# A change to a kernel

A Trainium2 kernel in raw Bass. Each change is traced through the code before it is run; then its result is given, and at the end why.

## The inputs

From the reference program:

~~~python
D_MODEL = 1024
BATCH = 1
SEQ = 256
DEPTH = 1
DEC_BATCH = 8
DEC_SEQ = 8
PAST_LEN = 2048
PAGE_SIZE = 128
MIX_WIDTH = D_MODEL
LRU_WIDTH = MIX_WIDTH // 2
SGU_WIDTH = MIX_WIDTH - LRU_WIDTH
HEAD_DIM = 64
LRU_HEADS = LRU_WIDTH // HEAD_DIM
SGU_HEADS = SGU_WIDTH // HEAD_DIM
N_OUT_GROUPS = MIX_WIDTH // HEAD_DIM
CHUNK = 128
CONV_WIDTH = 4
LRU_C = 8.0
IN_COLS = 2 * LRU_WIDTH + 2 * SGU_WIDTH
N_EXPERTS = 64
TOP_K = 8
EXPERT_DIM = D_MODEL // 4
SHARED_DIM = D_MODEL // 4
ROUTED_SCALE = 2.5
EPS = 1e-6
kernel_name = 'hymba_style_rglru_sgu_moe_adaln_step'
~~~

The reference program's inputs, by name, type and shape:

~~~text
x_prompt: float32 [1, 256, 1024]
x_sample: float32 [8, 8, 1024]
c_prompt: float32 [1, 1024]
c_sample: float32 [8, 1024]
state_lru_h: float32 [1, 8, 512]
state_conv: float32 [1, 8, 3, 512]
ada_w: float32 [1, 1024, 6144]
ada_b: float32 [1, 6144]
norm_mix_g: float32 [1, 1024]
norm_ffn_g: float32 [1, 1024]
w_in: float32 [1, 1024, 2048]
conv_w: float32 [1, 4, 512]
conv_b: float32 [1, 512]
gate_r_w: float32 [1, 8, 64, 64]
gate_r_b: float32 [1, 512]
gate_i_w: float32 [1, 8, 64, 64]
gate_i_b: float32 [1, 512]
lru_lambda: float32 [1, 512]
sgu_norm_g: float32 [1, 512]
sgu_w: float32 [1, 8, 128, 128]
sgu_b: float32 [1, 8, 128]
out_norm_g: float32 [1, 1024]
w_out: float32 [1, 1024, 1024]
router_w: float32 [1, 1024, 64]
router_bias: float32 [1, 64]
exp_w_gate: float32 [1, 64, 1024, 256]
exp_w_up: float32 [1, 64, 1024, 256]
exp_w_down: float32 [1, 64, 256, 1024]
shared_w_gate: float32 [1, 1024, 256]
shared_w_up: float32 [1, 1024, 256]
shared_w_down: float32 [1, 256, 1024]
final_norm_g: float32 [1024]
~~~

## The kernel

This version passes the check below. Parts that the changes do not touch are left out, as marked.

~~~python
from contextlib import ExitStack
import concourse.bass as bass
from concourse import mybir
F32 = mybir.dt.float32
U32 = mybir.dt.uint32
BF16 = mybir.dt.bfloat16
I32 = mybir.dt.int32
ALU = mybir.AluOpType
ACT = mybir.ActivationFunctionType
AX = mybir.AxisListType.X
P = 128
D = 1024
KT = D // P
NPR = 256
NB, NT = 8, 8
T = NPR + NB * NT
TILES = [(0, 128), (128, 128), (256, 64)]
# ... lines 18 to 21 left out
FE = 256
NSEQ = 9
# ... lines 24 to 26 left out
SLOTS = 4
# ... lines 28 to 32 left out
def build(nc, io):
    with ExitStack() as ctx:
        ctx.enter_context(nc.allow_non_contiguous_dma(reason="small transposed bias rows"))
        def sb(name, shape, dt=F32):
            return ctx.enter_context(nc.sbuf_tensor(name, shape, dt))
# ... lines 38 to 42 left out
        gu = [sb(f"gu{s}", [P, KT, 512]) for s in range(SLOTS)]
        dn = sb("dn", [P, SLOTS, 2 * D])
        x = sb("x", [P, 3, D])
        xn = sb("xn", [P, 3, D])
        xT = sb("xT", [P, KT, T])
        mb = sb("mb", [P, 2, 2, D])
        gmod = sb("gmod", [P, 2, D])
        gn = sb("gn", [P, D])
        sh = sb("sh", [P, 3, D])
        et = sb("et", [P, 7296])
        ident = sb("ident", [P, P])
# ... lines 54 to 67 stand in the diff
        idx = sb("idx", [P, U, 2], U32)
        pick_out = sb("pick_out", [P, U, 2, 2])
        hc = sb("hc", [P, CT, 36])
# ... lines 71 to 73 left out
        xc, rr, aa, ii, dd, ga = (lru(n) for n in range(6))
# ... lines 75 to 79 left out
        xap = part(CT * (SEG + NB * SS)).rearrange("p (c t) -> p c t", c=CT)
# ... lines 81 to 86 left out
        mods = part(12 * P).rearrange("p (j n) -> p j n", j=12)
# ... lines 88 to 113 left out
        up_s = hid_f[0:64, 0:FE]
# ... lines 115 to 123 left out
        top = mbf[:, 960:984].rearrange("p (t e) -> p t e", t=3)
        tg = mbf[:, 1440:1440 + 576].bitcast(BF16).rearrange("p (t e c m) -> p t e c m", t=3, c=2, m=3)
        gpart = mbf[:, 2048:2240].rearrange("p (t e) -> p t e", t=3)
# ... lines 127 to 139 stand in the diff
        ld_piece = [sem(f"ld_piece{i}") for i in range(SLOTS)]
        ld_gu = [sem(f"ld_gu{i}") for i in range(SLOTS)]
        ld_dn = [sem(f"ld_dn{i}") for i in range(SLOTS)]
        ld_shared_gu, ld_shared_dn = sem("ld_shared_gu"), sem("ld_shared_dn")
# ... lines 144 to 148 left out
        ada_p = io["ada_w"][0].rearrange("(p k) (j n) -> j p k n", k=KT, n=512)
        win_p = io["w_in"][0].rearrange("(p k) (j n) -> j p k n", k=KT, n=512)
        wout_p = io["w_out"][0].rearrange("(k p) (j n) -> j p k n", p=P, n=512)
        eg = io["exp_w_gate"][0].rearrange("e (p k) f -> e p k f", k=KT)
        eu = io["exp_w_up"][0].rearrange("e (p k) f -> e p k f", k=KT)
        ed = io["exp_w_down"][0].rearrange("e (p j) n -> e p (j n)", j=2)
        PIECES = ([("ada", j) for j in range(4)] + [("in", 0), ("ada", 4), ("ada", 5), ("in", 1), ("ada", 6), ("ada", 7),
# ... lines 156 to 158 left out
        SH_NO = NP
        E_NO = NP + 1
        SH_SLOT = SH_NO % SLOTS
        def used(n):
            if n == SH_NO:
                return s["sh_ready"], 3
            kind, j = PIECES[n]
            if kind == "ada":
                return s["mod_ready"], j + 1
            if kind == "in":
# ... lines 169 to 174 left out
        TP = {}
        for n in (["c"] + [f"x{t}{h}" for t in range(3) for h in range(2)] + ["ch", "w0", "w1", "ws"]
                  + [f"g{c}" for c in range(CT)] + ["s0", "s1", "s2", "y0", "y1", "y2", "hc"]
                  + [f"z{t}{h}" for t in range(3) for h in range(2)] + ["pos"]):
            TP[n] = len(TP)
        def tp_bank(n):
# ... lines 181 to 192 stand in the diff
        vrs = small[:, 9:12]
        s8 = small[:, 12:16]
        lam = chT[:, :, 39]
        sp = [small[:, 16 + 4 * n:20 + 4 * n] for n in range(8)]
        fss = small[:, 52:55]
        skipped = small[0:1, 16:16 + 2 * U]
        frs = small[:, 55:58]
# ... lines 200 to 203 left out
        def bc_view(b, n):
            return bank[b][0:n, :].rearrange("p (a j n) -> p a j n", a=2, j=2)
        block = ctx.enter_context(nc.Block())
        @block.sync
        def _(sync):
            sync.dma_start(crow[0:1, :], io["c_prompt"]).then_inc(s["ld_c"], 16)
            sync.dma_start(crow[1:NSEQ, :], io["c_sample"]).then_inc(s["ld_c"], 16)
            for n, (kind, j) in enumerate(PIECES):
                if n == 1:
                    bsrc = io["ada_b"].rearrange("o (j g n) -> o j g n", j=12, g=4)
                    for g in range(4):
                        sync.dma_start(adab[32 * g:32 * g + 32], bsrc[:, :, g, :].to_broadcast([32, 12, P])).then_inc(s["ld_adab"], 16)
                    sync.dma_start(x[:, 0:2, :], io["x_prompt"][0].rearrange("(t p) n -> p t n", p=P)).then_inc(s["ld_x"], 16)
                    sync.dma_start(x[0:64, 2, :], io["x_sample"].rearrange("b t n -> (b t) n")).then_inc(s["ld_x"], 16)
                if n == 3:
                    sync.dma_start(gn[:, :], io["norm_mix_g"].to_broadcast([P, D])).then_inc(s["ld_gn"], 16)
# ... lines 220 to 226 left out
                sync.dma_start(gu[n % SLOTS][:, :, :], src).then_inc(ld_piece[n % SLOTS], 16)
            sync.wait_ge(*used(SH_NO - SLOTS))
            for c, name in enumerate(("shared_w_gate", "shared_w_up")):
                sync.dma_start(gu[SH_SLOT][:, :, c * FE:(c + 1) * FE],
                               io[name][0].rearrange("(p k) f -> p k f", k=KT)).then_inc(ld_shared_gu, 16)
            def load_gu(r, i, u):
# ... lines 233 to 235 left out
                else:
                    sync.wait_ge(s["gu_done"], g - (SLOTS - 1))
                e = i * U + u
                sync.dma_start(gu[gslot(u)][:, :, 0:FE], eg[e]).then_inc(ld_gu[gslot(u)], 16)
                sync.dma_start(gu[gslot(u)][:, :, FE:2 * FE], eu[e]).then_inc(ld_gu[gslot(u)], 16)
# ... lines 241 to 281 left out
            for t, (t0, n) in enumerate(TILES):
                for b, dst in ((0, xn), (1, sh)):
                    sync.dma_start(dst[0:n, t, :], acc_rows[b][2 * t0:2 * (t0 + n), :].rearrange("(p h) n -> p (h n)", h=2)).then_inc(acc_back[t], 16)
            for t, (t0, n) in enumerate(TILES):
# ... lines 286 to 290 left out
            sync.wait_ge(s["v_out"], 16)
        @block.gpsimd
        def _(pool):
# ... lines 294 to 315 stand in the diff
            pool.tensor_tensor(sc1, sc1, xs_pre, ALU.mult).then_inc(s["pool_step"], 1)
            pool.wait_ge(s["pool_step"], 1)
            pool.tensor_tensor(xs_pre, xs_pre, sc1, ALU.add).then_inc(s["pool_step"], 1)
            pool.wait_ge(s["pool_step"], 2)
            pool.tensor_tensor(xn[0:64, 2, :].rearrange("t (k p) -> t p k", k=KT), xs_pre.rearrange("t (p k) -> t p k", k=KT),
                               mb[0:64, 0, 1, :].rearrange("t (p k) -> t p k", k=KT), ALU.add).then_inc(s["xn_done_s"], 1)
            pool.wait_ge(s["ld_sgu"], 16)
            pool.affine_select(out=wnat, in_=wnat, compare_op=ALU.is_ge, fill=0.0, base=0,
                               pattern=[[0, 8], [-1, P]], channel_multiplier=1).then_inc(s["msk"], 1)
            pool.wait_ge(s["ld_wsn"], 16 * NB)
            pool.affine_select(out=wsn[0:64, :, :], in_=wsn[0:64, :, :], compare_op=ALU.is_ge, fill=0.0, base=0,
                               pattern=[[0, 8], [-1, 64]], channel_multiplier=1).then_inc(s["msk"], 1)
            pool.wait_ge(s["v_done"], 3)
            pool.dma_start(io["v_sample"].rearrange("o b t n -> (o b t) n"), vv[0:64, 2, :]).then_inc(s["v_out"], 16)
# ... lines 330 to 333 left out
            pool.dma_start(io["conv_sample"].rearrange("o b j n -> (o b j) n"), hrow[12:36, :]).then_inc(s["out_small"], 16)
            pool.wait_ge(s["mix_free"], 1)
            pool.memset(et[:, 0:2048], 0.0).then_inc(s["xg_zero"], 1)
# ... lines 337 to 342 stand in the diff
            def is_full(r, i, u):
                return pool.value_load(cnt_i[0:1, bass.ds(i * U + u, 1)], min_val=0, max_val=T) > (r * ROUND + 64)
            def gather(r, i, u):
                e = r * NE + i * U + u
                full = is_full(r, i, u)
                pool.wait_ge(s["idx_ready"], e + 1)
                if not (isinstance(e, int) and e < 2):
                    pool.wait_ge(s["xt_ready"], e - 1)
# ... lines 351 to 404 left out
        def _(act):
# ... lines 406 to 425 left out
            def xT_back(name, t):
                t0, n = TILES[t]
                for h in range(2):
                    act.wait_ge(s["tp_ready"], TP[f"{name}{t}{h}"] + 1)
                    act.activation(xT[:, 4 * h:4 * h + 4, t0:t0 + n],
                                   tp_bank(f"{name}{t}{h}")[:, :].rearrange("p (k n) -> p k n", k=4)[:, :, 0:n], ACT.Copy).then_inc(s["tp_evac"], 1)
# ... lines 432 to 434 left out
            rows = [(0, io["state_conv"][0].rearrange("b j n -> (b j) n")), (24, io["state_lru_h"][0]), (32, io["conv_w"][0]),
# ... lines 436 to 453 left out
            act.dma_start(wrt[:, :, :], io["router_w"][0].rearrange("(p k) e -> p k e", k=KT)).then_inc(s["ld_router"], 16)
            act.dma_start(rbias[:, :], io["router_bias"].to_broadcast([P, NE])).then_inc(s["ld_router"], 16)
            act.wait_ge(s["softp"], 2)
            act.activation(sp[1], sp[1], ACT.Exp, scale=-1.0).then_inc(s["softp_exp"], 1)
            act.wait_ge(s["x_pre"], 3)
            act.dma_start(gn[:, :], io["norm_ffn_g"].to_broadcast([P, D])).then_inc(s["gn_ffn"], 16)
            def prj(kind, n):
                act.wait_ge(s["prj_ready"], prj_no[(kind, n)] + 1)
                return prj_bank((kind, n))
            act.wait_ge(s["conv_step"], 1)
            for c in range(CT):
                b = prj("xa", c)
                link(act.activation(xap[:, c, CW - 1:SEG], b[:, 0:NPR], ACT.Copy))
                act.activation(xap[:, c, SEG:].rearrange("p (b j) -> p b j", b=NB)[:, :, CW - 1:],
                               b[:, NPR:T].rearrange("p (b j) -> p b j", b=NB), ACT.Copy).then_inc(s["prj_evac"], 1)
# ... lines 469 to 471 left out
            for c in range(CT):
                act.activation(rr[:, c, :], prj("r", c)[:, 0:T], ACT.Sigmoid, bias=chT[:, c, 37:38]).then_inc(s["prj_evac"], 1)
            for c in range(CT):
                act.activation(ii[:, c, :], prj("i", c)[:, 0:T], ACT.Sigmoid, bias=chT[:, c, 38:39]).then_inc(s["prj_evac"], 1)
            for g in range(4):
                b = bc_view(4 + prj_no[("gm", g)] % 4, P)
                act.wait_ge(s["prj_ready"], prj_no[("gm", g)] + 1)
                act.activation(gmod_view(0, g), b[:, 0], ACT.Copy).then_inc(s["gm_in"], 1)
                act.activation(gmod_view(1, g), b[0:64, 1], ACT.Copy).then_inc(s["prj_evac"], 1)
# ... lines 481 to 488 left out
            act.activation(rr, rr, ACT.Sqrt).then_inc(s["lru_sqrt"], 1)
            act.wait_ge(s["xn_free"], 1)
            def gelu(kind, dst):
                for t, (t0, n) in enumerate(TILES):
                    b = prj(kind, t)
                    if t < 2:
                        act.activation(dst[:, t, :], b[:, :], ACT.Gelu_apprx_tanh).then_inc(s["prj_evac"], 1)
                    else:
                        act.activation(dst[0:64, 2, 0:FE], b[0:64, 0:FE], ACT.Gelu_apprx_tanh).then_inc(s["gelu_half"], 1)
                        act.activation(dst[0:64, 2, FE:W], b[64:P, 0:FE], ACT.Gelu_apprx_tanh).then_inc(s["prj_evac"], 1)
            gelu("v", vv)
            act.wait_ge(s["gelu_half"], 1)
            for t, (t0, n) in enumerate(TILES):
                act.wait_ge(s["prj_evac"], prj_no[("v", t)] + 1)
# ... lines 503 to 541 stand in the diff
                    act.activation(up_s, bank[4 + t][64:P, 0:FE], ACT.Copy).then_inc(s["up_moved"], 1)
                if t:
                    act.wait_ge(s["sh_hid"], t)
                act.activation(sgs[0:n, :], bank[4 + t][0:n, 0:FE], ACT.Silu).then_inc(s["sh_act"], 1)
            def shared_out(t):
                n = TILES[t][1]
                for c in range(2):
                    act.wait_ge(s["sh_down_ready"], min(2 * t + c, 4) + 1)
                    b = bank[5 + c][:, :] if t < 2 else bank[5][64 * c:64 * c + 64, :]
                    act.activation(sh[0:n, t, c * HALF:(c + 1) * HALF], b, ACT.Copy).then_inc(s["sh_evac"], 1)
            act.wait_ge(s["out_small"], 64)
            shared_out(0)
            def xt1(r, i, u):
                act.wait_ge(s["xt_ready"], r * NE + i * U + u + 1)
                act.activation(xt[:, 1].rearrange("p k h n -> p (k h n)"), bank[3][:, :], ACT.Copy).then_inc(s["xt1_evac"], 1)
            def gates(r, i, u):
                e = r * NE + i * U + u
                act.wait_ge(s["gu_done"], e + 1)
                if not (isinstance(e, int) and e == 0):
                    act.wait_ge(s["hid_ready"], e)
                act.activation(sg[0:64, :], bank[u % 2][0:64, :], ACT.Silu).then_inc(s["sg_evac"], 1)
                act.activation(up[0:64, :], bank[u % 2][64:P, :], ACT.Copy).then_inc(s["up_evac"], 1)
            def y1(r, i, u):
                e = r * NE + i * U + u
                act.wait_ge(s["y_ready"], e + 1)
                act.wait_ge(s["idx_ready"], e + 1)
                if not (isinstance(e, int) and e < 2):
                    act.wait_ge(scattered[1], 16 * e - 16)
                act.activation(yo[:, u % 2, 1, :], bank[6][:, :], ACT.Copy, scale=pick_out[:, u, 1, 1:2]).then_inc(s["y1_evac"], 1)
# ... lines 571 to 593 left out
            for t, (t0, n) in enumerate(TILES):
# ... lines 595 to 597 left out
                act.activation(frs[0:n, t:t + 1], frs[0:n, t:t + 1], ACT.Sqrt).then_inc(s["fin_rs"], 1)
        @block.tensor
        def _(pe):
            def tp_wait(n):
                if TP[n] >= 2:
                    pe.wait_ge(s["tp_evac"], TP[n] - 1)
# ... lines 604 to 617 left out
            def prj_wait(kind, n):
# ... lines 619 to 622 left out
            def channels(kind, j):
                w = piece("in", j)
                for c in range(CT):
                    b = prj_wait(kind, c)
                    for k in range(KT):
                        mm = pe.matmul(b[:, 0:T], w[:, k, c * P:(c + 1) * P], xT[:, k, :], start=(k == 0), stop=(k == KT - 1))
                    mm.then_inc(s["prj_ready"], 1)
            def tile_product(b, t, w, width, ks=range(KT)):
                t0, n = TILES[t]
                for k in ks:
                    if t < 2:
                        mm = pe.matmul(b[:, 0:width], xT[:, k, t0:t0 + n], w[:, k, :], start=(k == 0), stop=(k == KT - 1))
                    else:
                        for c in range(2):
                            mm = pe.matmul(b[64 * c:64 * c + 64, 0:width // 2], xT[:, k, t0:t0 + n],
                                           w[:, k, c * width // 2:(c + 1) * width // 2], start=(k == 0), stop=(k == KT - 1))
                return mm
            def tokens(kind, j):
                w = piece("in", j)
# ... lines 642 to 651 stand in the diff
            for k in range(KT):
                mm = pe.transpose(b[:, 32 * k:32 * k + NSEQ], crow[:, k::KT], ident[0:NSEQ, 0:NSEQ])
            mm.then_inc(s["tp_ready"], 1)
            pe.wait_ge(s["tp_evac"], 1)
            def keep_warm(n, b=4):
                for _ in range(n):
# ... lines 658 to 665 stand in the diff
                    pe.wait_ge(s["xn_done_s"], 1)
                else:
                    pe.wait_ge(s[done], t + 1)
                for h in range(2):
                    b = tp_wait(f"{name}{t}{h}")
# ... lines 671 to 684 stand in the diff
            channels("xa", 0)
            pe.wait_ge(s["ld_ch"], 16 * 8)
            b = tp_wait("ch")
            for c in range(CT):
                mm = pe.transpose(b[:, 41 * c:41 * c + 41], chrow[0:41, c * P:(c + 1) * P], ident[0:41, 0:41])
            mm.then_inc(s["tp_ready"], 1)
# ... lines 691 to 694 left out
            pe.wait_ge(s["ld_rg"], 64)
            pe.wait_ge(s["conv_done"], 1)
            for kind, wt in (("r", wr), ("i", wi)):
                for c in range(CT):
                    pe.matmul(prj_wait(kind, c)[:, 0:T], wt[:, c, :], xc[:, c, :], start=True, stop=True).then_inc(s["prj_ready"], 1)
            pe.wait_ge(s["msk"], 2)
            for h in range(2):
# ... lines 702 to 704 left out
                mm.then_inc(s["tp_ready"], 1)
# ... lines 706 to 708 left out
            mm.then_inc(s["tp_ready"], 1)
            pe.wait_ge(s["mod_evac"], 6)
            for g in range(4):
                b = 4 + prj_no[("gm", g)] % 4
                prj_wait("gm", g)
                spread(b, 0, g, 4, 6)
                spread(b, 1, g, 4, 6, FE).then_inc(s["prj_ready"], 1)
# ... lines 716 to 720 left out
            for c in range(CT):
                pe.matmul(tp_wait(f"g{c}")[:, 0:T], blk[:, :], dd[:, c, :], start=True, stop=True).then_inc(s["tp_ready"], 1)
            def spread_ffn(w, kind):
                for g in range(4):
                    prj_wait(kind, g)
# ... lines 726 to 735 stand in the diff
                for g in range(8):
                    w = wT[:, g, :] if t < 2 else wsT[0:64, g, :]
                    mm = pe.matmul(b[0:n, g * 64:(g + 1) * 64], w, vv[0:n, t, g * 64:(g + 1) * 64], start=True, stop=True)
                mm.then_inc(s["tp_ready"], 1)
# ... lines 740 to 743 left out
            def wout(t, ks):
                t0, n = TILES[t]
                for c in range(2):
                    b = bank[WO_BANK[2 * t + c]] if t < 2 else bank[WO_BANK[4]]
                    if t < 2:
                        for k in ks:
                            mm = pe.matmul(b[:, :], xT[:, k, t0:t0 + n], w[c][:, k, :], start=(k == 0), stop=(k == KT - 1))
                        if ks[-1] == KT - 1:
                            mm.then_inc(s["wout_ready"], 1)
                if t == 2:
                    for k in ks:
                        for c in range(2):
                            mm = pe.matmul(b[64 * c:64 * c + 64, :], xT[:, k, t0:t0 + n], w[c][:, k, :], start=(k == 0), stop=(k == KT - 1))
                    if ks[-1] == KT - 1:
                        mm.then_inc(s["wout_ready"], 1)
            for t in range(3):
                wout(t, range(4))
            pe.wait_ge(s["lru_h"], 2)
            def turn_y(t):
                n = TILES[t][1]
                pe.wait_ge(s["yb_step"], 7 * t + 7)
                b = tp_wait(f"y{t}")
# ... lines 766 to 771 stand in the diff
            wout(0, range(4, KT))
# ... lines 773 to 778 stand in the diff
            mm.then_inc(s["tp_ready"], 1)
            pe.wait_ge(s["tp_evac"], TP["y2"] + 1)
            wout(2, range(4, KT))
            def shared_gu(t):
                tile_product(bank[4 + t], t, gu[SH_SLOT], 2 * FE).then_inc(s["sh_ready"], 1)
            def logits(t):
                t0, n = TILES[t]
# ... lines 786 to 811 stand in the diff
            for t, (t0, n) in enumerate(TILES):
                for q in range(t + 1):
# ... lines 814 to 819 left out
            mm.then_inc(s["tp_ready"], 1)
            tile_product(bank[5], 1, gu[SH_SLOT], 2 * FE, range(4, KT)).then_inc(s["sh_ready"], 1)
            def pick(r, i, u):
                e = r * NE + i * U + u
                pe.wait_ge(s["sel_built"], e + 1)
                if isinstance(e, int) and e == 0:
                    pe.wait_ge(s["sc_done"], 3)
                else:
                    pe.wait_ge(s["gate_ready"], e)
# ... lines 829 to 833 left out
                mm.then_inc(s["sel_ready"], 1)
            def turn_x(r, i, u, full):
# ... lines 836 to 838 left out
                if isinstance(e, int) and e == 0:
                    pe.wait_ge(s["sc_done"], 3)
                    pe.wait_ge(s["tp_evac"], len(TP))
                else:
                    pe.wait_ge(s["xt0_evac"], e)
                    pe.wait_ge(s["xt1_evac"], e)
# ... lines 845 to 851 left out
                mm.then_inc(s["xt_ready"], 1)
            def gate_up(r, i, u, full):
                e = r * NE + i * U + u
                pe.wait_ge(ld_gu[gslot(u)], 8 * (e - u % SLOTS) + 32)
                pe.wait_ge(s["xt0_evac"], e + 1)
                pe.wait_ge(s["xt1_evac"], e + 1)
                if isinstance(e, int) and e < 2:
                    pe.wait_ge(s["gf_in"], 8)
# ... lines 860 to 925 left out
            def shared_down(t):
                t0, n = TILES[t]
                pe.wait_ge(s["sh_hid"], t + 1)
                if t:
                    pe.wait_ge(s["h_evac"], t)
                for j in range(2):
                    mm = pe.transpose(bank[4][:, j * P:j * P + n], shid[0:n, j * P:(j + 1) * P], ident[0:n, 0:n])
                mm.then_inc(s["h_ready"], 1)
# ... lines 934 to 939 left out
                pe.wait_ge(s["h_evac"], t + 1)
                def product(c, j):
                    dst = bank[5 + c][:, :] if t < 2 else bank[5][64 * c:64 * c + 64, :]
# ... lines 943 to 951 left out
                        mm = product(1, j)
                    mm.then_inc(s["sh_down_ready"], 1)
            def rounds(r):
                pick(r, 0, 0)
                if r == 0:
                    shared_gu(2)
                pick(r, 0, 1)
                if r == 0:
                    shared_down(0)
                turn_x(r, 0, 0, is_full(r, 0, 0))
# ... lines 962 to 974 left out
        def _(dve):
# ... lines 976 to 980 left out
            def tp_get(n):
                dve.wait_ge(s["tp_ready"], TP[n] + 1)
                return tp_bank(n)
            dve.memset(cT[:, :, :], 0.0).then_inc(s["cT_zero"], 1)
            dve.memset(wr, 0.0).then_inc(s["blk_zero"], 1)
            dve.memset(wi, 0.0).then_inc(s["blk_zero"], 1)
            dve.memset(wsn[0:64], 0.0).then_inc(s["blk_zero"], 1)
# ... lines 988 to 990 left out
            dve.memset(halfc[0:64, :], float(OOB)).then_inc(s["consts_v"], 1)
            dve.memset(halfc[64:P, :], float(OOB + 1)).then_inc(s["consts_v"], 1)
            dve.memset(blk[:, :], 0.0).then_inc(s["consts_v"], 1)
            dve.wait_ge(s["consts_v"], 3)
# ... lines 995 to 1000 stand in the diff
            dve.wait_ge(s["sumsq"], 3)
            for t, (t0, n) in enumerate(TILES):
                dve.tensor_scalar(rstd[0:n, t:t + 1], ssq[0:n, t:t + 1], 1.0 / D, EPS, ALU.mult, ALU.add).then_inc(s["rs_in"], 1)
            dve.wait_ge(s["rs_in"], 3)
            dve.memset(rstd[64:P, 2:3], 1.0).then_inc(dve_link, 1)
            nl[0] += 1
            dve.wait_ge(dve_link, nl[0])
            dve.reciprocal(rstd, rstd).then_inc(s["rs_in"], 1)
            def mod(j):
                dve.wait_ge(s["mod_ready"], j + 1)
                dve.tensor_tensor(mods[:, j, :], bank[j % 2][:, 0:P], adab[:, j, :], ALU.add).then_inc(s["mod_evac"], 1)
            dve.wait_ge(s["ld_adab"], 64)
# ... lines 1013 to 1016 left out
            dve.wait_ge(s["ld_gn"], 16)
            for t, (t0, n) in enumerate(TILES):
                dst = work[:, t * D:(t + 1) * D] if t < 2 else xs_pre
                dve.scalar_tensor_tensor(dst, x[0:n, t, :], rstd[0:n, t:t + 1], gn[0:n, :], ALU.mult, ALU.mult).then_inc(s["x_pre"], 1)
# ... lines 1021 to 1025 left out
            def normed(t, done, work):
# ... lines 1027 to 1029 left out
                dve.tensor_tensor(xn[0:n, t, :].rearrange("t (k p) -> t p k", k=KT), work[0:n, :].rearrange("t (p k) -> t p k", k=KT),
                                  mb[0:n, 0, w, :].rearrange("t (p k) -> t p k", k=KT), ALU.add).then_inc(s[done], 1)
# ... lines 1032 to 1036 left out
            for t in range(2):
                w = work[:, t * D:(t + 1) * D]
                link(dve.scalar_tensor_tensor(w, mb[:, 1, 0, :], 1.0, w, ALU.add, ALU.mult))
                dve.tensor_tensor(xn[:, t, :].rearrange("t (k p) -> t p k", k=KT), w.rearrange("t (p k) -> t p k", k=KT),
                                  mb[:, 0, 0, :].rearrange("t (p k) -> t p k", k=KT), ALU.add).then_inc(s["xn_done"], 1)
            dve.wait_ge(s["tp_evac"], TP["x21"] + 1)
            dve.memset(small[:, 60:61], 0.0).then_inc(s["xn_free"], 1)
            dve.tensor_copy(chT[:, :, :], tp_get("ch")[:, 0:41 * CT].rearrange("p (c r) -> p c r", c=CT)).then_inc(s["tp_evac"], 1)
# ... lines 1045 to 1087 left out
                dve.tensor_copy(wT[:, 4 * h:4 * h + 4, :], tp_get(f"w{h}")[:, :].rearrange("p (g q) -> p g q", g=4)).then_inc(s["tp_evac"], 1)
            dve.tensor_copy(wsT[0:64], tp_get("ws")[0:64, :].rearrange("p (g q) -> p g q", g=8)).then_inc(s["tp_evac"], 1)
            dve.wait_ge(s["expd"], 2 * CT)
            link(dve.tensor_tensor(ii, ii, xc, ALU.mult))
            dve.tensor_scalar(dd, rr, -1.0, 1.0, ALU.mult, ALU.add).then_inc(s["lru_den"], 1)
            dve.wait_ge(s["lru_den"], 1)
            dve.reciprocal(dd, dd).then_inc(s["lru_den"], 1)
            dve.wait_ge(s["lru_den"], 2)
            dve.scalar_tensor_tensor(rr, rr, -2.0, dd, ALU.mult, ALU.mult).then_inc(s["lru_den"], 1)
# ... lines 1097 to 1110 left out
            dve.tensor_copy(hc[:, :, 1:9], xc[:, :, NPR:].rearrange("p c (b j) -> p c b j", b=NB)[:, :, :, NT - 1]).then_inc(s["lru_h"], 1)
# ... lines 1112 to 1114 left out
            dve.tensor_tensor(dd, ga, ga, ALU.mult).then_inc(s["ya_sq"], 1)
            mod(8)
            mod(9)
            for c in range(CT):
                dve.tensor_scalar(dd[:, c, :], tp_get(f"g{c}")[:, 0:T], EPS, None, ALU.add).then_inc(s["tp_evac"], 1)
            dve.wait_ge(s["tp_evac"], TP[f"g{CT - 1}"] + 1)
            for c in range(4):
                dve.reciprocal(dd[:, c, :], dd[:, c, :]).then_inc(s["gms_eps"], 1)
            dve.memset(small[:, 61:62], 0.0).then_inc(s["gms_eps"], 1)
            dve.wait_ge(s["gv_sq"], 3)
            for t, (t0, n) in enumerate(TILES):
# ... lines 1126 to 1130 left out
            dve.wait_ge(s["ld_rows"], 16 * 11)
            for t, (t0, n) in enumerate(TILES):
                dve.scalar_tensor_tensor(vv[0:n, t, :], vv[0:n, t, :], vrs[0:n, t:t + 1], vg_row[0:n, :], ALU.mult, ALU.mult).then_inc(s["v_done"], 1)
            dve.wait_ge(s["gms_sqrt"], 1)
            link(dve.tensor_tensor(ga, ga, dd, ALU.mult))
            mod(10)
# ... lines 1137 to 1145 stand in the diff
                sq = wnat[0:n, 0:4, :].rearrange("p g q -> p (g q)")
                bs = (bsT if t < 2 else bsS)[0:n, :].rearrange("p (g o) -> p g o", o=1).to_broadcast([n, 8, 64])
                st = 7 * t
                uu = us[0:n, t, :]
                dve.tensor_tensor(v3(sq), v3(tp_get(f"s{t}")[0:n, :]), bs, ALU.add).then_inc(s["tp_evac"], 1)
                dve.wait_ge(s["tp_evac"], TP[f"s{t}"] + 1)
                dve.wait_ge(s["prj_evac"], prj_no[("u", t)] + 1)
                if t == 2:
                    dve.wait_ge(s["gelu_half"], 2)
# ... lines 1155 to 1158 left out
                gs = small[0:n, 16:24]
# ... lines 1160 to 1162 left out
                dve.wait_ge(s["yb_step"], st + 4)
                dve.tensor_tensor(uu, uu, og_row[0:n, :], ALU.mult).then_inc(s["yb_step"], 1)
                dve.wait_ge(s["yb_step"], st + 5)
# ... lines 1166 to 1173 stand in the diff
            scales("gn_ffn", 16)
            dve.wait_ge(s["mod_scaled"], 2)
            work = et[:, 4096 + HALF:4096 + HALF + D]
            def residual(t):
                n = TILES[t][1]
                for c in range(2):
                    q = min(2 * t + c, 4)
                    src = bank[WO_BANK[q]][0:n, :]
# ... lines 1182 to 1191 left out
            def norm2(t):
                n = TILES[t][1]
                dve.wait_ge(s["x2_sq"], t + 1)
                dve.tensor_scalar(rstd[0:n, t:t + 1], ssq[0:n, t:t + 1], 1.0 / D, EPS, ALU.mult, ALU.add).then_inc(s["rs2_in"], 1)
                dve.wait_ge(s["rs2_in"], 2 * t + 1)
                dve.reciprocal(rstd[0:n, t:t + 1], rstd[0:n, t:t + 1]).then_inc(s["rs2_in"], 1)
                dve.wait_ge(s["rs2"], t + 1)
                if t == 0:
                    dve.wait_ge(s["v_out"], 16)
                normed(t, "xn_ready", work)
                dve.wait_ge(s["xn_ready"], t + 1)
            residual(0)
            norm2(0)
            dve.tensor_copy(hrow[0:36, :], tp_get("hc")[0:36, :]).then_inc(s["tp_evac"], 1)
            dve.wait_ge(s["tp_evac"], TP["hc"] + 1)
            dve.memset(small[:, 62:63], 0.0).then_inc(s["hc_done"], 1)
            residual(1)
            dve.wait_ge(s["x2_done"], 2)
            norm2(1)
            residual(2)
            dve.wait_ge(s["x2_done"], 3)
            norm2(2)
            dve.memset(score[64:P, 2, :], 0.5).then_inc(s["pad_set"], 1)
            dve.memset(pos[64:P, 2, :], 0.0).then_inc(s["pad_set"], 1)
            def over_e(ap):
                return ap.rearrange("p (t o) -> p t o", o=1).to_broadcast([P, 3, NE])
            dve.wait_ge(s["sc_done"], 3)
            dve.wait_ge(s["ld_router"], 32)
            link(dve.tensor_tensor(biased, score, rbias[:, :].rearrange("p (o e) -> p o e", o=1).to_broadcast([P, 3, NE]), ALU.add))
# ... lines 1221 to 1249 left out
            dve.tensor_copy(cnt_i[:, 0:NE], b[:, 3 * NE:4 * NE]).then_inc(s["tp_evac"], 1)
            dve.wait_ge(s["tp_evac"], TP["pos"] + 1)
            dve.memset(small[:, 58:59], 0.0).then_inc(s["flags"], 1)
# ... lines 1253 to 1266 left out
                dve.tensor_copy(shT[:, :, 0:n], bank[4][:, 0:2 * P].rearrange("p (j n) -> p j n", j=2)[:, :, 0:n]).then_inc(s["h_evac"], 1)
            def select(r, i, u):
                e = r * NE + i * U + u
                if not (isinstance(e, int) and e == 0):
                    dve.wait_ge(s["sel_ready"], e)
                for t, (t0, n) in enumerate(TILES):
                    ins = dve.tensor_scalar(sel[0:n, t, :], iota_s[0:n, :], pos[0:n, t, bass.ds(i * U + u, 1)], None, ALU.is_equal)
                ins.then_inc(s["sel_built"], 1)
            def index(r, i, u):
                e = r * NE + i * U + u
                dve.wait_ge(s["sel_ready"], e + 1)
# ... lines 1278 to 1280 left out
                dve.tensor_reduce(pick_out[:, u], bank[7][:, 0:12].rearrange("p (b c m) -> p b c m", b=2, c=2), AX, ALU.add)\
                   .then_inc(s["gate_ready"], 1)
                dve.wait_ge(s["gate_ready"], e + 1)
                dve.tensor_scalar(idx[:, u, :], pick_out[:, u, :, 0], halfc[:, 0:1], None, ALU.add).then_inc(s["idx_ready"], 1)
            def xt0(r, i, u):
                dve.wait_ge(s["xt_ready"], r * NE + i * U + u + 1)
                dve.tensor_copy(xt[:, 0].rearrange("p k h n -> p (k h n)"), bank[2][:, :]).then_inc(s["xt0_evac"], 1)
            def hidden(r, i, u):
                e = r * NE + i * U + u
                dve.wait_ge(s["up_evac"], e + 1)
                if not (isinstance(e, int) and e == 0):
                    dve.wait_ge(s["ht_ready"], e)
                dve.tensor_tensor(hid[0:64].rearrange("t b j p -> t b p j"), sg[0:64, :].rearrange("t (b p j) -> t b p j", b=2, j=2),
                                  up[0:64, :].rearrange("t (b p j) -> t b p j", b=2, j=2), ALU.mult).then_inc(s["hid_ready"], 1)
            def ht(r, i, u):
# ... lines 1296 to 1298 left out
                dve.tensor_copy(hT.rearrange("p b j n -> p (b j n)"), bank[4][:, 0:256]).then_inc(s["ht_evac"], 1)
            def y0(r, i, u):
# ... lines 1301 to 1304 left out
                dve.tensor_scalar(yo[:, u % 2, 0, :], bank[5][:, :], pick_out[:, u, 0, 1:2], None, ALU.mult).then_inc(s["y0_evac"], 1)
            def body(r, i, first=False, last=False):
                for u in range(U):
# ... lines 1308 to 1315 left out
                        xt0(r, i + (u + 1) // U, (u + 1) % U)
                    hidden(r, i, u)
# ... lines 1318 to 1323 stand in the diff
                if r == 0:
                    shared_hidden(0)
# ... lines 1326 to 1335 left out
                if r == 0:
                    dve.wait_ge(s["gf_in"], 8)
# ... lines 1338 to 1380 left out
def kernel(**inputs):
# ... lines 1382 to 1386 left out
    for name in _INS:
        a = np.ascontiguousarray(inputs[name])
        arrays[f"in_{name}"] = a
        io[name] = nc.dram_tensor(f"in_{name}", a.shape, mybir.dt.from_np(a.dtype), kind="ExternalInput").ap()
    for name, shape in _OUTS:
        io[name] = nc.dram_tensor(f"out_{name}", shape, F32, kind="ExternalOutput").ap()
# ... lines 1393 to 1395 left out
~~~

## The check

Each version is built for the chip and then run in the instruction-level simulator with its race detector on. The run must end, and the outputs must be finite and agree with the reference within bounds. A version can fail by a data race, a semaphore race, a deadlock, NaN or inf, wrong values, a read of memory that it has not written, or a refusal by the build. The simulator fills memory that was never written with NaN and refuses most reads of bytes that still belong to an earlier tile.

## Change 1, to the kernel above

~~~diff
--- before.py
+++ after.py
@@ -54,14 +54,13 @@
         ones = sb("ones", [P, P])
         upper = sb("upper", [P, P])
         blk = sb("blk", [P, P])
-        spread_p = sb("spread_p", [P, P])
-        spread_s = sb("spread_s", [P, 64])
         cT = sb("cT", [P, KT, 32])
         chT = sb("chT", [P, CT, 41])
         small = sb("small", [P, 64])
         wrt = sb("wrt", [P, KT, NE])
         rbias = sb("rbias", [P, NE])
         iota_s = sb("iota_s", [P, 256])
+        spread_s = iota_s[:, :].rearrange("p (g n) -> p g n", g=4)
         tokc = sb("tokc", [P, 3])
         halfc = sb("halfc", [P, 1])
         cnt_i = sb("cnt_i", [P, NE + 1], I32)
@@ -127,13 +126,13 @@
         cmax = mbf[:, 1400:1401]
         rsc = mbf[:, 1408:1420]
         bank = [ctx.enter_context(nc.psum_tensor(f"bank{b}", [P, 512], F32)) for b in range(8)]
-        names = """v_out consts consts_v cT_zero spreads blk_zero ld_c ld_x ld_ch ld_adab ld_gn ld_rg ld_sgu ld_wsn ld_rows ld_router
+        names = """v_out consts consts_v cT_zero blk_zero ld_c ld_x ld_ch ld_adab ld_gn ld_rg ld_sgu ld_wsn ld_rows ld_router
             acc_zeroed zero_ready csilu tp_ready tp_evac mod_ready mod_evac sumsq sumsq_v rs_in rstd_ready
             bc_ready bc_evac_v bc_evac_a gm_in ffn_in gf_ready gf_in up_moved wo_moved mod_scaled xn_done xn_done_s xn_ready xn_free prj_ready prj_evac conv_step conv_done softp softp_exp
             gates_done expd lru_den lru_sqrt lru_u lru_h ya_sq gms_eps gms_sqrt ya_done msk gv_sq v_rs v_sqrt v_done
             yb_step yb_sqrt out_small_ready out_small wout_ready x2_done x2_sq rs2_in rs2 sc_done route_step routed
             logit_done mask_done tok_written sh_ready sh_act sh_hid sh_down_ready sh_evac final_gn gf_back
-            xg_zero h_ready h_evac x_pre pool_step gelu_half sel_built sel_ready idx_ready gate_ready xt_ready xt0_evac xt1_evac gu_done sg_evac up_evac hid_ready
+            xg_zero spread_in iota_in table_in h_ready h_evac x_pre pool_step gelu_half sel_built sel_ready idx_ready gate_ready xt_ready xt0_evac xt1_evac gu_done sg_evac up_evac hid_ready
             ht_ready ht_evac y_ready y0_evac y1_evac pool_go pad_set pos_shifted flags
             fin_step pre_done fin_sq fin_rs out_done gn_ffn gn_fin hc_done mix_free vq""".split()
         s = {n: sem(n) for n in names}
@@ -181,12 +180,12 @@
             return bank[2 + TP[n] % 2]
         PRJ = ([("xa", c) for c in range(CT)] + [("ga", c) for c in range(CT)] + [("r", c) for c in range(CT)]
                + [("i", c) for c in range(CT)] + [("gm", g) for g in range(4)] + [("v", t) for t in range(3)]
-               + [("fp", g) for g in range(4)] + [("fs", g) for g in range(4)] + [("u", t) for t in range(3)])
+               + [("fp", g) for g in range(4)] + [("u", t) for t in range(3)] + [("fs", g) for g in range(4)])
         prj_no = {n: i for i, n in enumerate(PRJ)}
         def prj_bank(n):
             return bank[4 + prj_no[n] % 4]
         WO_BANK = [4, 5, 6, 7, 0]
-        GF_BANK = [1, 5, 0, 6]
+        GF_BANK = [1, 0, 6, 1]
         rstd = small[:, 0:3]
         ssq = small[:, 3:6]
         vss = small[:, 6:9]
@@ -294,22 +293,12 @@
             pool.memset(ident[:, :], 0.0).then_inc(s["consts"], 1)
             pool.memset(ones[:, :], 1.0).then_inc(s["consts"], 1)
             pool.memset(upper[:, :], 1.0).then_inc(s["consts"], 1)
-            pool.memset(spread_p[:, :], 0.0).then_inc(s["spreads"], 1)
-            pool.memset(spread_s[:, :], 0.0).then_inc(s["spreads"], 1)
             pool.wait_ge(s["consts"], 3)
             pool.affine_select(out=ident[:, :], in_=ident[:, :], compare_op=ALU.not_equal, fill=1.0, base=0,
                                pattern=[[-1, P]], channel_multiplier=1).then_inc(s["consts"], 1)
             pool.affine_select(out=upper[:, :], in_=upper[:, :], compare_op=ALU.is_gt, fill=0.0, base=0,
                                pattern=[[1, P]], channel_multiplier=-1).then_inc(s["consts"], 1)
-            pool.iota(iota_s[:, :], allow_small_or_imprecise_dtypes=True, pattern=[[64, 2], [0, 2], [1, 64]], base=0, channel_multiplier=0).then_inc(s["consts"], 1)
             pool.iota(tokc[:, :], allow_small_or_imprecise_dtypes=True, pattern=[[2 * P, 3]], base=-OOB, channel_multiplier=2).then_inc(s["consts"], 1)
-            for g in range(4):
-                pool.wait_ge(s["spreads"], 2 * g + 2)
-                pool.affine_select(out=spread_p[:, :], in_=spread_p[:, :], compare_op=ALU.not_equal, fill=1.0, base=-32 * g,
-                                   pattern=[[0, P]], channel_multiplier=1).then_inc(s["spreads"], 1)
-                ss = spread_s[:, :].rearrange("p (b t) -> p b t", b=NB)
-                pool.affine_select(out=ss, in_=ss, compare_op=ALU.not_equal, fill=1.0, base=-32 * g - 1,
-                                   pattern=[[-1, NB], [0, NT]], channel_multiplier=1).then_inc(s["spreads"], 1)
             pool.wait_ge(s["x_pre"], 3)
             pool.wait_ge(s["bc_evac_a"], 4)
             sc1 = mb[0:64, 1, 1, :]
@@ -337,6 +326,8 @@
             for t, (t0, n) in enumerate(TILES):
                 pool.wait_ge(s["xn_ready"], t + 1)
                 pool.dma_start(xn_rows[t0:t0 + n, :], xn[0:n, t, :]).then_inc(s["tok_written"], 16)
+            pool.wait_ge(s["gf_ready"], 4)
+            pool.iota(iota_s[:, :], allow_small_or_imprecise_dtypes=True, pattern=[[64, 2], [0, 2], [1, 64]], base=0, channel_multiplier=0).then_inc(s["iota_in"], 1)
             pool.wait_ge(s["tok_written"], 48)
             pool.wait_ge(s["xg_zero"], 1)
             pool.wait_ge(s["acc_zeroed"], 32)
@@ -503,39 +494,51 @@
                 act.activation(us[0:n, t, :], vv[0:n, t, :], ACT.Square, accum_out=vss[0:n, t:t + 1]).then_inc(s["gv_sq"], 1)
             act.wait_ge(s["v_rs"], 4)
             act.activation(vrs, vrs, ACT.Sqrt).then_inc(s["v_sqrt"], 1)
-            act.wait_ge(s["gms_eps"], 5)
-            act.activation(dd, dd, ACT.Sqrt).then_inc(s["gms_sqrt"], 1)
             act.wait_ge(s["xn_done"], 2)
             act.wait_ge(s["xn_done_s"], 1)
-            for w, kind in enumerate(("fp", "fs")):
+            def ffn_back(w, kind):
                 for g in range(4):
                     act.wait_ge(s["prj_ready"], prj_no[(kind, g)] + 1)
                     act.activation(mb_view(w, g), bc_view(4 + prj_no[(kind, g)] % 4, (P, 64)[w]), ACT.Copy).then_inc(s["prj_evac"], 1)
+            ffn_back(0, "fp")
+            act.wait_ge(s["gms_eps"], 5)
+            act.activation(dd, dd, ACT.Sqrt).then_inc(s["gms_sqrt"], 1)
             act.wait_ge(s["gv_sq"], 3)
             gelu("u", us)
+            ffn_back(1, "fs")
             for t, (t0, n) in enumerate(TILES):
                 act.wait_ge(s["yb_step"], 7 * t + 6)
                 act.activation(small[0:n, 16:24], small[0:n, 16:24], ACT.Sqrt).then_inc(s["yb_sqrt"], 1)
+            for t, (t0, n) in enumerate(TILES):
+                act.wait_ge(s["tp_ready"], TP[f"y{t}"] + 1)
+                act.activation(xT[:, 4:8, t0:t0 + n], tp_bank(f"y{t}")[:, :].rearrange("p (k n) -> p k n", k=4)[:, :, 0:n],
+                               ACT.Copy).then_inc(s["tp_evac"], 1)
             for t, (t0, n) in enumerate(TILES):
                 if t == 2:
                     act.wait_ge(s["wout_ready"], 5)
                     act.activation(wo_hi, bank[WO_BANK[4]][64:P, :], ACT.Copy).then_inc(s["wo_moved"], 1)
+                    xT_back("z", 1)
                 act.wait_ge(s["x2_done"], t + 1)
                 act.activation(sqy[0:n, :], x[0:n, t, :], ACT.Square, accum_out=ssq[0:n, t:t + 1]).then_inc(s["x2_sq"], 1)
                 act.wait_ge(s["rs2_in"], 2 * t + 2)
                 act.activation(rstd[0:n, t:t + 1], rstd[0:n, t:t + 1], ACT.Sqrt).then_inc(s["rs2"], 1)
-                if t:
-                    xT_back("z", t - 1)
-            for g in range(4):
+                if t == 0:
+                    xT_back("z", 0)
+            def gf_back(g):
                 b = bc_view(GF_BANK[g], P)
                 act.wait_ge(s["gf_ready"], g + 1)
                 act.activation(gmod_view(0, g), b[:, 0], ACT.Copy).then_inc(s["gf_in"], 1)
                 act.activation(gmod_view(1, g), b[0:64, 1], ACT.Copy).then_inc(s["gf_in"], 1)
             xT_back("z", 2)
+            gf_back(0)
+            gf_back(1)
+            act.activation(small[0:1, 59:60], rstd[0:1, 0:1], ACT.Sigmoid).then_inc(s["table_in"], 1)
             act.wait_ge(s["pad_set"], 2)
             act.wait_ge(s["logit_done"], 3)
             for t, (t0, n) in enumerate(TILES):
                 act.activation(score[0:n, t, :], bank[7][0:n, t * NE:(t + 1) * NE], ACT.Sigmoid).then_inc(s["sc_done"], 1)
+            gf_back(2)
+            gf_back(3)
             for t, (t0, n) in enumerate(TILES):
                 act.wait_ge(s["sh_ready"], t + 1)
                 if t == 2:
@@ -642,10 +645,12 @@
                 for t in range(3):
                     tile_product(prj_wait(kind, t), t, w, W).then_inc(s["prj_ready"], 1)
             def spread(b, w, g, j0, j1, col=0):
-                rows = slice(32 * g, 32 * g + 32)
-                return pe.matmul(bank[b][0:(P, 64)[w], col:col + (j1 - j0) * P], (spread_p, spread_s)[w][rows, :],
-                                 mods[rows, j0:j1, :], start=True, stop=True)
-            pe.wait_ge(s["consts"], 7)
+                if w == 0:
+                    rows = ident[:, 32 * g:32 * g + 1].to_broadcast([P, P])
+                else:
+                    rows = spread_s[:, g, :]
+                return pe.matmul(bank[b][0:(P, 64)[w], col:col + (j1 - j0) * P], rows, mods[:, j0:j1, :], start=True, stop=True)
+            pe.wait_ge(s["consts"], 6)
             pe.wait_ge(s["csilu"], 1)
             pe.wait_ge(s["consts_v"], 5)
             b = tp_wait("c")
@@ -658,8 +663,8 @@
                     pe.matmul(bank[b][:, 0:P], ones[:, :], ident[:, :], start=True, stop=True)
             for j in range(4):
                 ada(j)
-                if j in (1, 2):
-                    keep_warm(16 * j)
+                if j == 2:
+                    keep_warm(20)
             def turn(name, done, t):
                 t0, n = TILES[t]
                 if done == "xn_done" and t == 2:
@@ -671,14 +676,14 @@
                     for k in range(4):
                         mm = pe.transpose(b[:, k * P:k * P + n], xn[0:n, t, (4 * h + k) * P:(4 * h + k + 1) * P], ident[0:n, 0:n])
                     mm.then_inc(s["tp_ready"], 1)
-            pe.wait_ge(s["spreads"], 10)
+            pe.wait_ge(s["spread_in"], 1)
             pe.wait_ge(s["mod_evac"], 4)
             for w in (1, 0):
                 for g in range(4):
                     mm = spread(g if w else 4 + g, w, g, 0, 4)
                 mm.then_inc(s["bc_ready"], 1)
             pe.wait_ge(s["bc_evac_a"], 4)
-            keep_warm(16, 0)
+            keep_warm(20, 0)
             for t in range(3):
                 turn("x", "xn_done", t)
             pe.wait_ge(s["tp_evac"], TP["x21"] + 1)
@@ -726,10 +731,10 @@
                     spread(4 + prj_no[(kind, g)] % 4, w, g, 6, 10).then_inc(s["prj_ready"], 1)
             pe.wait_ge(s["mod_evac"], 10)
             spread_ffn(0, "fp")
-            spread_ffn(1, "fs")
             tokens("u", 2)
             ada(10)
             ada(11)
+            spread_ffn(1, "fs")
             pe.wait_ge(s["v_done"], 3)
             for t, (t0, n) in enumerate(TILES):
                 b = tp_wait(f"s{t}")
@@ -766,6 +771,7 @@
                 for k in range(4):
                     mm = pe.transpose(b[:, k * P:k * P + n], us[0:n, t, k * P:(k + 1) * P], ident[0:n, 0:n])
                 mm.then_inc(s["tp_ready"], 1)
+            pe.wait_ge(s["tp_evac"], TP["s2"] + 1)
             turn_y(0)
             turn_y(1)
             pe.wait_ge(s["tp_evac"], TP["y0"] + 1)
@@ -773,6 +779,7 @@
             turn_y(2)
             pe.wait_ge(s["tp_evac"], TP["y1"] + 1)
             wout(1, range(4, KT))
+            pe.wait_ge(s["tp_evac"], TP["y2"] + 1)
             b = tp_wait("hc")
             for c in range(CT):
                 mm = pe.transpose(b[0:36, c * P:(c + 1) * P], hc[:, c, :], ident[:, :])
@@ -786,26 +793,31 @@
                 for k in range(KT):
                     mm = pe.matmul(bank[7][0:n, t * NE:(t + 1) * NE], xT[:, k, t0:t0 + n], wrt[:, k, :], start=(k == 0), stop=(k == KT - 1))
                 mm.then_inc(s["logit_done"], 1)
+            def spread_gf(g):
+                spread(GF_BANK[g], 0, g, 10, 12)
+                spread(GF_BANK[g], 1, g, 10, 12, FE).then_inc(s["gf_ready"], 1)
             turn("z", "xn_ready", 0)
             pe.wait_ge(s["tp_evac"], TP["z01"] + 1)
-            pe.wait_ge(ld_shared_gu, 32)
             pe.wait_ge(s["ld_router"], 32)
             logits(0)
-            shared_gu(0)
+            pe.wait_ge(ld_shared_gu, 32)
+            tile_product(bank[4], 0, gu[SH_SLOT], 2 * FE, range(4))
             turn("z", "xn_ready", 1)
+            tile_product(bank[4], 0, gu[SH_SLOT], 2 * FE, range(4, KT)).then_inc(s["sh_ready"], 1)
+            pe.wait_ge(s["tp_evac"], TP["z11"] + 1)
+            logits(1)
+            turn("z", "xn_ready", 2)
             pe.wait_ge(s["x2_done"], 3)
             pe.wait_ge(s["mod_evac"], 12)
             for c in range(2, 4):
                 pe.matmul(bank[1][:, c * P:(c + 1) * P], ident[:, :], ident[:, :], start=True, stop=True)
-            for g in range(4):
-                spread(GF_BANK[g], 0, g, 10, 12)
-                spread(GF_BANK[g], 1, g, 10, 12, FE).then_inc(s["gf_ready"], 1)
-            pe.wait_ge(s["tp_evac"], TP["z11"] + 1)
-            logits(1)
-            turn("z", "xn_ready", 2)
+            spread_gf(0)
+            spread_gf(1)
             pe.wait_ge(s["tp_evac"], TP["z21"] + 1)
             logits(2)
-            pe.wait_ge(s["gf_in"], 8)
+            spread_gf(2)
+            pe.wait_ge(s["gf_in"], 2)
+            spread_gf(3)
             tile_product(bank[5], 1, gu[SH_SLOT], 2 * FE, range(4))
             pe.wait_ge(s["mask_done"], 1)
             b = tp_wait("pos")
@@ -995,6 +1007,9 @@
             dve.memset(blk[0:64, 0:64], 1.0 / 64).then_inc(s["consts_v"], 1)
             dve.memset(blk[64:P, 64:P], 1.0 / 64).then_inc(s["consts_v"], 1)
             dve.wait_ge(s["cT_zero"], 1)
+            dve.wait_ge(s["consts"], 6)
+            dve.tensor_copy(spread_s.rearrange("p g (b t) -> p g b t", b=NB),
+                            ident[:, :].rearrange("p (g r o) -> p g r o", g=4, o=1)[:, :, 1:NSEQ, :].to_broadcast([P, 4, NB, NT]))               .then_inc(s["spread_in"], 1)
             dve.tensor_copy(cT[:, :, 0:NSEQ], tp_get("c")[:, 0:256].rearrange("p (k c) -> p k c", k=KT)[:, :, 0:NSEQ]).then_inc(s["tp_evac"], 1)
             dve.memset(dnf[:, 0:2560], 0.0).then_inc(s["zero_ready"], 1)
             dve.wait_ge(s["sumsq_v"], 2)
@@ -1137,9 +1152,6 @@
             mod(11)
             for c in range(CT):
                 dve.tensor_scalar(xT[:, c, :], ga[:, c, :], chT[:, c, 40:41], None, ALU.mult).then_inc(s["ya_done"], 1)
-            def y_back(t):
-                t0, n = TILES[t]
-                dve.tensor_copy(xT[:, 4:8, t0:t0 + n], tp_get(f"y{t}")[:, :].rearrange("p (k n) -> p k n", k=4)[:, :, 0:n]).then_inc(s["tp_evac"], 1)
             for t, (t0, n) in enumerate(TILES):
                 def v3(ap):
                     return ap.rearrange("p (g d) -> p g d", g=8)
@@ -1166,8 +1178,6 @@
                 dve.reciprocal(gs, gs).then_inc(s["yb_step"], 1)
                 dve.wait_ge(s["yb_sqrt"], t + 1)
                 dve.tensor_tensor(v3(uu), v3(uu), gs.rearrange("p (g o) -> p g o", o=1).to_broadcast([n, 8, 64]), ALU.mult).then_inc(s["yb_step"], 1)
-            for t in range(3):
-                y_back(t)
             dve.memset(small[:, 63:64], 0.0).then_inc(s["mix_free"], 1)
             dve.wait_ge(s["gm_in"], 4)
             dve.wait_ge(s["prj_evac"], len(PRJ))
@@ -1318,6 +1328,8 @@
                     if not (first and u == 0):
                         y0(*before)
             def rounds(r):
+                if r == 0:
+                    dve.wait_ge(s["iota_in"], 1)
                 select(r, 0, 0)
                 index(r, 0, 0)
                 select(r, 0, 1)
~~~

### Trace

**Step 1, hunks in order.**
- `spread_p` goes; `spread_s` becomes a [P,4,64] view of `iota_s`.
- Semaphore `spreads` goes; `spread_in`, `iota_in`, `table_in` come.
- `PRJ` order becomes fp, u, fs. `GF_BANK` goes from [1,5,0,6] to [1,0,6,1].
- Pool: spread construction removed; the `iota_s` iota moves behind `gf_ready` 4.
- ACT: `ffn_back` split around `gms_sqrt` and `gelu("u")`; y evacuations come to ACT; `xT_back("z", 0)` moves into t == 0 and z1 ahead of x2_done 3; `gf_back` split around the scores; a dummy Sigmoid is added.
- PE: `spread` contracts over all partitions; `consts` 6; keep_warm counts change; fs follows ada(11); waits for s2 and y2 added; shared_gu(0) split; gf spreads moved, with `gf_in` 8 becoming 2.
- DVE: builds `spread_s`; `y_back` removed; waits `iota_in`.

**Step 2, constants.** Is `consts` 6 reachable? Three memsets, two affine_selects and the tokc iota give 6. DVE writes `spread_s[p,g,b,t] = ident[p, 32g+1+b]`, since the slice is `1:NSEQ`, that is 8 columns repeated 8 times. The removed affine_select put 1 where p = 32g+1+b, the same matrix. The w == 0 operand is column 32g of `ident` broadcast, with its 1 at p = 32g. Now 128 rows of `mods` enter each product. Rows that were unused must be finite, because 0 times NaN is NaN. `adab` is loaded for four groups of 32 rows, `cT` is zeroed over its 32 columns, and `mod` adds all 128 rows of the bank. The inner lines of `ada` are left out, but that DVE read already needed all rows written. Values agree.

**Step 3, iota_s lifetime.** The last `spread_s` read is w = 1 of spread_gf(3), which carries the fourth `gf_ready`. Pool waits 4, writes, and increments `iota_in`; DVE waits 1 before `select(0,0)`. That order holds.

**Step 4, PRJ numbering.** fp = 23..26, u = 27..29, fs = 30..33, and the total stays 34. Banks are 4 + n%4: fp 7,4,5,6; u 7,4,5; fs 6,7,4,5. PE issues fp, u, fs and ACT evacuates fp, u, fs. Is there a cycle? ACT's `gms_eps` wait needs DVE's g evacuations, which come before DVE waits `gms_sqrt`. PE's ada(11) needs mod(10), which follows `gms_sqrt`, and ACT reaches that after fp alone. The fs spreads come after u was issued. No cycle appears in the printed lines.

**Step 5, y evacuation on ACT.** `tp_evac` now has DVE for s0..s2 and ACT for y0..y2. Could y0's increment stand in for s2's? PE waits `TP["s2"] + 1` before turn_y(0), so all three s increments have arrived before y0 exists. Before hc it waits `TP["y2"] + 1`, so the ACT increments are in before hc's transpose. Those handovers are closed.

**Step 6, the next handover, hc to z.** Let H = TP["hc"], so z00 is H+1 and z01 is H+2. `tp_bank` alternates on `TP[n] % 2`, so hc and z01 share a bank. DVE evacuates hc; ACT evacuates z00.

PE, after hc: `pe.wait_ge(s["tp_evac"], TP["y2"] + 1)`, value H; then wout(2); then turn z0, which waits `xn_ready` 1. For z00, tp_wait needs TP-1 = H, already true. For z01 it needs H+1.

Who supplies H+1? DVE runs `norm2(0)`, whose `normed` increments `xn_ready`, and only afterwards issues `dve.tensor_copy(hrow[0:36, :], tp_get("hc")...)` with its `tp_evac` increment. So `xn_ready` 1 orders nothing about the hc copy.

ACT at t == 0: x2_done 1, rs2_in 2, Sqrt, then `xT_back("z", 0)`. It waits `tp_ready` z00+1, copies, and increments `tp_evac`. None of these waits follows the hc copy. Previously the call stood at t == 1 behind `x2_done` 2, which residual(1) produces after DVE's own `TP["hc"] + 1` wait, so hc's increment came first.

Now two increments, DVE's hc and ACT's z00, are unordered, and either can lift `tp_evac` from H to H+1.

**Step 7, consequences of step 6.** PE's z01 wait at H+1 can pass on z00's evacuation while the DVE read of hc's bank is open; the z01 transpose would then write that bank. DVE's own wait at `TP["hc"] + 1` can likewise pass on ACT's increment. In likely timing the hc copy finishes first, since z00 needs four transposes and an ACT copy, so the values would probably be right. The ambiguity does not depend on timing, however. Could a left-out line close it? `turn` is printed in full, and the lines after hc are printed. Only the rest of `tp_wait` is hidden; its printed wait is the count just used, and the passing code leaned on that count.

**Step 8, gf banks.** Bank 0 held wout(2), read by ACT (`wo_moved`) and residual(2); `x2_done` 3 stands before the spreads. Bank 1 held mod(11); `mod_evac` 12 covers it. Reuse of bank 1 for g = 3 waits `gf_in` 2, both increments of g = 0. Bank 6, g = 2: residual(1) is covered by `x2_done` 3. Who next writes bank 6? `shared_gu(2)` targets `bank[4 + t]` = bank 6, right after pick(0,0,0). The old `gf_in` 8 wait is gone. pick waits `sel_built` 1 and `sc_done` 3, but ACT's gf_back(2) comes after `sc_done` 3. `iota_in` rests on `gf_ready`, a PE signal, not on the evacuation. gate_up's `gf_in` 8 is later. So ACT's read of bank 6 and PE's write of it are unordered by the printed lines. pick's lines 829 to 833 and the DVE routing at 1221 to 1249 are left out and not guessed at. The Trainium skill's PSUM page makes two engines on one bank and quadrant a collision, to be guarded by semaphore. This is a second fault, met later.

**Step 9, remaining places.** Bank 4 for shared_gu(0) in two halves is continued with `start=(k == 0)` only at k = 0, and the z1 transposes between go to banks 2 and 3, so accumulation survives. The dummy Sigmoid reads `rstd[0:1,0:1]`, written by ACT's t == 0 Sqrt, with DVE, PE and `tp_ready` waits in between; it writes small column 59, which no printed line uses. shared_down(0) on banks 5 and 6 waits `sh_hid` 1, which follows ACT's gf_back(3).

**Step 10, weighing.** Two faults stand. The earlier is `tp_evac`: a wait at H+1 that either DVE's hc copy or ACT's z00 copy can meet. It holds on every schedule as an unordered pair of increments. The bank 6 data race comes after routing. The forecast is a semaphore race reported around the hc/z00/z01 handover, with a data race as the nearest alternative.

Verdict before the run: it fails with a semaphore race (chance of passing: 7 in 100).

### Result

The version failed with a semaphore race.

~~~text
SemaphoreRace: Activation (I-4756) increments semaphore 119:tp_evac from 22 to 23 and is not ordered after DVE (I-15233)'s wait for it >= 22, which can be met by DVE (I-15231) (incremented it to 22) and also by this update: on hardware the wait may pass after either.
~~~

## Trying a fix

Step 6 found this: H + 1 is 22; DVE's hc copy (I-15231) reaches it, `TP["hc"] + 1` is wait I-15233, and I-4756 is likely z00's ACT evacuation. ACT must follow that wait; `hc_done` 1 supplies it. The same moved call also stripped `logits(0)` of `x2_done` 2.

~~~diff
--- before.py
+++ after.py
@@ -524,4 +524,5 @@
                 act.activation(rstd[0:n, t:t + 1], rstd[0:n, t:t + 1], ACT.Sqrt).then_inc(s["rs2"], 1)
                 if t == 0:
+                    act.wait_ge(s["hc_done"], 1)
                     xT_back("z", 0)
             def gf_back(g):
@@ -800,4 +801,5 @@
             pe.wait_ge(s["tp_evac"], TP["z01"] + 1)
             pe.wait_ge(s["ld_router"], 32)
+            pe.wait_ge(s["x2_done"], 2)
             logits(0)
             pe.wait_ge(ld_shared_gu, 32)
@@ -967,4 +969,5 @@
                 pick(r, 0, 0)
                 if r == 0:
+                    pe.wait_ge(s["gf_in"], 8)
                     shared_gu(2)
                 pick(r, 0, 1)
@@ -1179,4 +1182,5 @@
                 dve.wait_ge(s["yb_sqrt"], t + 1)
                 dve.tensor_tensor(v3(uu), v3(uu), gs.rearrange("p (g o) -> p g o", o=1).to_broadcast([n, 8, 64]), ALU.mult).then_inc(s["yb_step"], 1)
+            dve.wait_ge(s["tp_ready"], TP["y2"] + 1)
             dve.memset(small[:, 63:64], 0.0).then_inc(s["mix_free"], 1)
             dve.wait_ge(s["gm_in"], 4)
~~~

`hc_done` follows DVE's wait, so ACT's increments follow it too. `x2_done` 2 keeps `logits(0)` off bank 7 until `residual(1)` has read it; `gf_in` 8 closes step 8's bank 6 race. The `y2` wait restores what `y_back` gave `mix_free`, likely needed where `us` shares storage. Every producer precedes its waiter without needing it, so no deadlock is expected. The risk is another ordering lost in left-out lines. Chance of passing: 82 in 100.

The patched version passed the check.

The pass confirms the patched set, not each hunk; it was not run on a chip. `hc_done` cures the reported race and gives up starting z00's copy beside hc's. The bank 7 and bank 6 waits answer orderings absent from the printed lines, though no run reported either. `gf_in` 6 would already cover bank 6. The `y2` wait rests on a guess about left-out storage and may add unneeded order.

## Why change 1 failed

The message's rule, for increments of 1 as here: an increment that a wait did not count is safe only when ordered after the wait or after the increments it counted. `x2_done` 2, before `xT_back("z", 0)`, had supplied that.

On a chip the same count lets PE's z01 wait pass on z00 while DVE still reads hc's bank 3. The PSUM page calls that a collision. It needs an unlikely timing and was not run.

The trace in hindsight. The forecast was right, and step 6 decided it, with the right pair and count.

False: step 10, "Two faults stand". By the printed lines there are three. The trace missed bank 7: `WO_BANK[3]` held the second half of `wout(1)`, while `logits(0)` writes `bank[7]` after only z01's evacuation, no longer behind `x2_done` 2. `residual(1)` could still be reading it. The patched version adds that wait; it was not run alone.

Step 8's bank 6 fault gains `gf_in` 8 in the patched version, though no run reported it. It rested partly on left-out lines, as did step 2's `ada` reading and step 4's "PE's ada(11) needs mod(10)": the wait in `ada` is not printed, and reuse of `bank[j % 2]` alone would need only mod(9). The original was protected by `gf_in` 8 before bank 5's product.

To carry over. When an evacuation moves earlier on one engine and shares a counting semaphore with another engine, check for each wait on it that every increment which the wait does not count is ordered after the wait, or after the increments that it counts. Check also which PSUM reads the old position had been protecting.
